# A change to a kernel

A Trainium2 kernel in raw Bass. Each change is traced through the code before it is run; then its result is given, and at the end why.

## The inputs

From the reference program:

~~~python
D_MODEL = 2048
BATCH = 1
SEQ = 256
DEPTH = 1
N_MIXERS = 4
MEM_LEN = 256
RMS_EPS = 1e-6
NEG = -1e30
BIG = 1e30
SSD_EXPAND = 2
SSD_D_INNER = SSD_EXPAND * D_MODEL
SSD_HEAD_DIM = 64
SSD_N_HEADS = SSD_D_INNER // SSD_HEAD_DIM
SSD_N_GROUPS = 8
SSD_HPG = SSD_N_HEADS // SSD_N_GROUPS
SSD_D_STATE = 128
SSD_CONV = 4
SSD_CHUNK = 128
SSD_CONV_DIM = SSD_D_INNER + 2 * SSD_N_GROUPS * SSD_D_STATE
SSD_IN_DIM = SSD_D_INNER + SSD_CONV_DIM + SSD_N_HEADS
NSA_HEAD_DIM = 128
NSA_N_HEADS = D_MODEL // NSA_HEAD_DIM
NSA_KV_GROUPS = 4
NSA_HPG = NSA_N_HEADS // NSA_KV_GROUPS
NSA_KV_DIM = NSA_KV_GROUPS * NSA_HEAD_DIM
NSA_CMP_BLOCK = 32
NSA_CMP_STRIDE = 16
NSA_CMP_HIDDEN = 256
NSA_SLC_BLOCK = 64
NSA_TOPK = 16
NSA_N_LOCAL = 2
NSA_WINDOW = 512
NSA_Q_BLOCK = 64
NSA_WIN_Q_BLOCK = 128
NSA_IN_DIM = NSA_N_HEADS * NSA_HEAD_DIM + 6 * NSA_KV_DIM + 3 * NSA_N_HEADS
SGU_CHUNK = 128
SGU_WIDTH = 2 * D_MODEL
SGU_GROUPS = 8
SGU_GROUP_DIM = SGU_WIDTH // SGU_GROUPS
XA_HEADS = 4
def setup_inputs(seed=0):
    out = dict(first_inputs(seed))
    for name, value in second_inputs(seed + 1).items():
        if name != "x":
            out[name + "_2"] = value
    return out
def setup_inputs(seed=0):
    import zlib
    import numpy as np
    out = dict(_drawn_inputs(seed))
    spreads = {}
    factors = {'ffn_conv_b': 3.42,
     'kv_norm_g_2': 8.0,
     'fgate_b_2': 64.0,
     'norm1_g_2': 5.354,
     'norm2_g_2': 8.0,
     'conv_b_2': 8.0,
     'final_g_2': 7.958}
    for name, (base, spread) in spreads.items():
        noise = np.random.default_rng([zlib.crc32(name.encode()), seed]).standard_normal(out[name].shape)
        drawn = base * np.exp(spread * noise) if base else spread * noise
        out[name] = __import__('jax').numpy.asarray(drawn.astype(out[name].dtype))
    for name, factor in factors.items():
        out[name] = (out[name] * factor).astype(out[name].dtype)
    return out
~~~

## The kernel

This version passes the check below. Parts that the changes do not touch are left out, as marked.

~~~python
from contextlib import ExitStack
import numpy as np
import concourse.bass as bass
from concourse import mybir
F32 = mybir.dt.float32
F32R = mybir.dt.float32r
ALU = mybir.AluOpType
ACT = mybir.ActivationFunctionType
AX_X = mybir.AxisListType.X
P = 128
L = 256
TT = L // P
D = 2048
KC = D // P
BLK = 512
# ... lines 16 to 19 left out
GROUPS, HPG, HD, NST = 8, 8, 64, 128
HEADS = GROUPS * HPG
DI = HEADS * HD
XS_COL, B_COL, C_COL, DT_COL = DI, 2 * DI, 2 * DI + GROUPS * NST, 2 * DI + 2 * GROUPS * NST
CONV_CH = (DI + 2 * GROUPS * NST) // P
SSD_TAPS = 4
# ... lines 26 to 28 left out
FC = F // P
FB = F // BLK
FFN_TAPS = 3
# ... lines 32 to 62 left out
U_SSD = 0
BCD = 2 * NST + HEADS
# ... lines 65 to 89 left out
N_X, N_Y, N_P1, N_H1, N_MEM, N_P2, N_H2, N_P3, N_1, N_CKV, N_2, N_FIN = range(12)
TRANSPOSED = [N_X, N_H1, N_MEM, N_H2, N_1, N_2]
BY_TILE = [N_H1, N_H2, N_1, N_2]
BY_GROUP = [N_X, N_MEM]
FIRST_TILE_ORDER = (1, 0, 2, 3)
FIRST_TILE_BANK = (1, 0, 2, 3)
# ... lines 96 to 101 left out
TURNED = [k for k, (_kind, _, _) in enumerate(IN2_UNITS) if _kind not in ("odd", "bv")]
# ... lines 103 to 118 left out
    use, n = {}, [0] * 4
    for name, i, b in order:
        use[name, i] = (b, n[b])
# ... lines 122 to 124 left out
T_PLAN = [("params0", (0, 0, 1, 0)), (N_X, (2,) * 4), ("params", (1, 1, 1, 0)),
# ... lines 126 to 133 left out
class Chain:
    def __init__(self, eng, sem):
        self.eng, self.sem, self.n, self.reg, self.per = eng, sem, 0, None, 0
    def __call__(self, ins):
        self.n += 1
        ins.then_inc(self.sem, 1)
        self.eng.wait_ge(self.sem, self.n if self.reg is None else self.reg * self.per + self.n)
# ... lines 141 to 150 left out
def program(nc, I, out):
    with ExitStack() as ctx:
        def sb(name, shape, dt=F32):
            return ctx.enter_context(nc.sbuf_tensor(name, shape, dt))
        def sem(name):
            return ctx.enter_context(nc.semaphore(name))
        hT = sb("hT", [P, KC, 2, L], F32R)
        hT_hi, hT_lo = hT[:, :, 0, :], hT[:, :, 1, :]
        raw = sb("raw", [P, 4, 4 * BLK])
        w_hi = sb("w_hi", [P, 4, 4 * BLK], F32R)
        w_lo = sb("w_lo", [P, 4, 4 * BLK], F32R)
# ... lines 162 to 257 left out
        PB = [ctx.enter_context(nc.psum_tensor(f"PB{k}", [P, BLK], F32)) for k in range(4)]
# ... lines 259 to 269 left out
        hi_ready, lo_ready = sem("hi_ready"), sem("lo_ready")
        quad_used = sem("quad_used")
        proj_evac = sem("proj_evac")
        tf = [sem(f"t{b}_full") for b in range(4)]
        te = [sem(f"t{b}_empty") for b in range(4)]
        xs_hi, xs_lo = sem("xs_hi"), sem("xs_lo")
        consts_ready, cols_ready = sem("consts_ready"), sem("cols_ready")
        rows0_landed, rows_landed = sem("rows0_landed"), sem("rows_landed")
# ... lines 278 to 283 stand in the diff
        ph_full = [sem(f"ph{b}_full") for b in range(4)]
        ph_empty = [sem(f"ph{b}_empty") for b in range(4)]
        bank_done, bank_squared = sem("bank_done"), sem("bank_squared")
        h_hi_done = sem("h_hi_done")
        exp_asked, exp_done = sem("exp_asked"), sem("exp_done")
        da_ready, acsT_ready, acsT_stored = sem("da_ready"), sem("acsT_ready"), sem("acsT_stored")
        acs_landed, diff_made, diff_ready = sem("acs_landed"), sem("diff_made"), sem("diff_ready")
        decay_ready, m_ready = sem("decay_ready"), sem("m_ready")
# ... lines 292 to 315 left out
        def quad(buf, j, n):
            return buf[:, j, :].rearrange("p (c n) -> p c n", c=4)[:, :, 0:n]
# ... lines 318 to 331 left out
        def col(name, k):
            return cols[:, bass.ds(k + COLS[name][0], 1)]
# ... lines 334 to 337 left out
        def keys(tt, causal=True):
# ... lines 339 to 341 left out
        ragged = [slice(0, P), slice(P, P + L)]
# ... lines 343 to 353 left out
        def h_bank(n, tt, b):
            if tt == 0 and n in BY_TILE:
                at = FIRST_TILE_BANK[b]
                return PB[at], ph_full[at], ph_empty[at], BY_TILE.index(n)
            if n in BY_GROUP:
                at, use = group_at(tt, b)
                return T[at], tf[at], te[at], TB[n][at] + use
            return T[b], tf[b], te[b], TB[n][b] + (tt if n not in BY_TILE else 0)
        def t_idx(n):
            return TRANSPOSED.index(n)
        def split_count(n, tt, b):
            if n in BY_GROUP:
                return 8 * t_idx(n) + 2 * b + tt + 1
            at = FIRST_TILE_ORDER.index(b) if tt == 0 and n in BY_TILE else b
            return 8 * t_idx(n) + 4 * tt + at + 1
# ... lines 369 to 382 left out
        def acc_landed(engine, k, unit, tt, nb):
            if tt == TT - 1 and nb == NB - 1:
                engine.wait_ge(quad_used, 4 * unit)
# ... lines 386 to 393 left out
        DOWN = {"wout": (U_WOUT, X_WOUT, DI // P // 4, bigc), "xo": (U_XO, X_XO, 1, xa_oT),
                "dn1": (U_DN1, X_DN1, FC // 4, bigc), "wo2": (U_WO2, X_WO2, KC // 4, mixT),
                "dn2": (U_DN2, X_DN2, FC // 4, bigc)}
        FFN = {1: (U_UP1, E_UP1, TB["up1"], "ffn_conv_w", "ffn_conv_b"),
# ... lines 398 to 407 left out
        def store_bank(engine, nb):
            s = slice(nb * BLK, (nb + 1) * BLK)
            engine.wait_ge(out_ready, nb)
            engine.dma_start(out[0, P:2 * P, s], tmp_big[:, 1, s]).then_inc(out_stored, 16)
        def gain_bank(engine, nb):
            s = slice(nb * BLK, (nb + 1) * BLK)
# ... lines 414 to 416 left out
        def _(sp):
            def load_up(q, w, c0, n, first=False, js=range(4)):
                for j in js:
                    if not first:
                        sp.wait_ge(lo_ready, q - 3 + j)
                    sp.dma_start(quad(raw, j, n), w[:, 4 * j:4 * j + 4, bass.ds(c0, n)]).then_inc(raw_landed[j], 16)
            def load_halves(q, w, c0):
                for j in range(4):
                    sp.wait_ge(lo_ready, q - 3 + j)
                    sp.dma_start(wide(raw, j), w[:, 8 * (j % 2):8 * (j % 2) + 8, bass.ds(c0 + 2 * NST * (j // 2), 2 * NST)])\
                        .then_inc(raw_landed[j], 16)
            def load_down(name):
                unit, _, n, _ = DOWN[name]
                def rows(q, chunk):
                    for j in range(4):
                        sp.wait_ge(lo_ready, q - 3 + j)
                        sp.dma_start(raw[:, j, :], down_w[name][:, bass.ds(chunk + j, 1), :].rearrange("p c n -> p (c n)"))\
# ... lines 434 to 444 left out
            def load_bcd(j):
                for c0, n, at, landed_at in ((B_COL, NST, 0, raw_landed), (C_COL, NST, NST, c_landed), (DT_COL, HEADS, 2 * NST, dt_landed)):
                    sp.dma_start(quad(raw, j, BCD)[:, :, at:at + n], w_ssd[:, 4 * j:4 * j + 4, c0:c0 + n]).then_inc(landed_at[j], 16)
            def load_x(j, tt, landed_at):
                at = slice(j * BLK, (j + 1) * BLK)
                sp.dma_start(xt[:, tt, at], I["x"][0, tt * P:(tt + 1) * P, at]).then_inc(landed_at, 16)
# ... lines 451 to 457 left out
            load_halves(4 * (U_SSD + 1), w_ssd, XS_COL)
            load_up(4 * (U_SSD + 2), w_ssd, 0, BLK)
            with nc.sync.Fori(2, GROUPS + 1) as g1:
                q = g1 * 12 + (4 * U_SSD - 12)
                for j in range(4):
                    sp.wait_ge(lo_ready, q - 3 + j)
                    for k in range(2):
                        sp.dma_start(quad(raw, j, 2 * NST)[:, :, k * NST:(k + 1) * NST],
# ... lines 466 to 476 left out
            for k, (kind, _, c) in enumerate(IN2_UNITS):
# ... lines 478 to 483 left out
                for j in range(4):
                    sp.wait_ge(lo_ready, 4 * U_ODD - 3 + j)
# ... lines 486 to 497 left out
        def _(pool):
# ... lines 499 to 538 left out
            def exponents(g):
# ... lines 540 to 542 left out
                for c in range(TT):
                    e = ssd_m[:, :, c * P:(c + 1) * P]
                    at_s = acs[:, c, bass.ds(g * HPG, HPG)].unsqueeze(2).broadcast_to([P, HPG, P])
                    ins = nc.gpsimd.tensor_tensor(e, e, at_s, ALU.subtract)
# ... lines 547 to 646 left out
        def _(act):
            def hi(q, land, j, n=4 * BLK, land_sem=None, first=False):
                act.wait_ge(land_sem or raw_landed[j], land)
                if not first:
                    act.wait_ge(quad_used, q - 3 + j)
                dst, src = (w_hi[:, j, :], raw[:, j, :]) if n == 4 * BLK else (quad(w_hi, j, n), quad(raw, j, n))
                nc.scalar.activation(dst, src, ACT.Copy).then_inc(hi_ready, 1)
# ... lines 654 to 656 left out
            def hi_bc(g, j):
                act.wait_ge(c_landed[j], g * 16 + 16)
                hi(g * 12 + 4 * U_SSD, g * 48 + landed(U_SSD), j, 2 * NST)
            def evac(q, pair, dst, norm, n=BLK, func=ACT.Copy, c0=0):
                act.wait_ge(rstd_done, nth(norm, TT - 1))
                act.wait_ge(quad_used, q + 4)
                for tt in range(TT):
                    ins = nc.scalar.activation(dst[:, tt, 0:n], PB[2 * pair + tt][:, c0:c0 + n], func, scale=rstd(norm)[:, tt:tt + 1])
# ... lines 665 to 667 left out
            def h_hi(n, tt, gain, k0, quads=None, banks=range(4)):
                for b in banks:
                    if quads is not None:
                        act.wait_ge(quad_used, quads + b)
                    bank, full, _, uses = h_bank(n, tt, b)
                    act.wait_ge(full, uses + 1)
                    for c in range(4):
                        k = 4 * b + c
                        ins = nc.scalar.activation(hT_hi[:, k, tt * P:(tt + 1) * P], bank[:, c * P:(c + 1) * P], ACT.Copy,
                                                   scale=col(gain, k0 + k))
                    ins.then_inc(h_hi_done, 1)
            def down_first(name, ready, js=range(4)):
                unit, _, _, src = DOWN[name]
                act.wait_ge(quad_used, 4 * unit - 3)
                for j in js:
                    ready(j)
                    nc.scalar.activation(hT_hi[:, j, :], src[:, j, :], ACT.Copy).then_inc(xs_hi, 1)
            def down_rest(name):
                unit, _, n, src = DOWN[name]
                with nc.scalar.Fori(0, n - 1) as i:
                    for j in range(4):
                        hi(i * 4 + 4 * (unit + 1), i * 16 + landed(unit + 1), j)
                        nc.scalar.activation(hT_hi[:, j, :], chunk(src, i * 4 + (4 + j)), ACT.Copy).then_inc(xs_hi, 1)
            def y_round(j, k):
                nc.scalar.activation(as_tokens(hT_hi[:, j, :]), y_tokens(chunk(bigc, k)), ACT.Copy, scale=col("ssd_norm_g", k))\
                    .then_inc(xs_hi, 1)
            def wout_first():
                act.wait_ge(quad_used, 4 * U_WOUT - 3)
# ... lines 696 to 703 left out
            def square_bank(n, tt, nb, src, scratch, each=None):
# ... lines 705 to 708 left out
                elif each is not None:
# ... lines 710 to 718 left out
            def after_down(unit, post, n, k, gain, k0, scratch=xn_big):
                if post is not None:
                    square_sums(post, k, unit, 0)
                hi_unit(unit, js=(0, 1))
                h_hi(n, 0, gain, k0, None, FIRST_TILE_ORDER[0:1])
                hi_unit(unit, js=(2,))
                if post is not None:
                    square_sums(post, k, unit, 1, (0,))
                act.wait_ge(quad_used, 4 * unit - 1)
                h_hi(n, 0, gain, k0, None, FIRST_TILE_ORDER[1:2])
                if post is not None:
                    square_sums(post, k, unit, 1, (1, 2, 3))
                act.wait_ge(quad_used, 4 * unit)
                h_hi(n, 0, gain, k0, None, FIRST_TILE_ORDER[2:3])
                hi_unit(unit, js=(3,))
                h_hi(n, 0, gain, k0, None, FIRST_TILE_ORDER[3:4])
                square_residual(n, k, 0, scratch)
                h_hi(n, 1, gain, k0, None, (0, 1))
                square_residual(n, k, 1, scratch)
                h_hi(n, 1, gain, k0, None, (2, 3))
            def hi_bcd(j):
# ... lines 740 to 745 stand in the diff
            act.wait_ge(pool_own, 2)
            nc.scalar.activation(mx[:, 0:1], ones[:, 0:1], ACT.Copy)
            act.wait_ge(cols_ready, 1)
            h_hi(N_X, 0, "norm_pre", 0, None, (0,))
# ... lines 750 to 758 stand in the diff
                evac(4 * U_SSD, 0, sp_tmp[0].rearrange("p (a h) -> p a h", a=TT), N_X, HEADS, c0=2 * NST)
                evac(4 * U_SSD, 0, u_bc0, N_X, 2 * NST)
            def time_steps_exp():
                act.wait_ge(small_landed, 48)
                nc.scalar.activation(a_log, a_log, ACT.Exp).then_inc(exp_done, 1)
                act.wait_ge(exp_asked, 1)
                nc.scalar.activation(sp_tmp[2], sp_tmp[2], ACT.Exp).then_inc(exp_done, 1)
# ... lines 766 to 768 left out
            def last_y_out():
                act.wait_ge(y_moved, 256 * (GROUPS - 1))
                for b in range(2):
                    act.wait_ge(tf[2 + b], tb[2 + b] + GROUPS + 1)
                    for c in range(2):
                        k = (GROUPS - 1) * 4 + (2 * b + c)
                        ins = nc.scalar.activation(y_tokens(bigc[:, k, :]), as_tokens(T2[2 + b][:, c, :]), ACT.Copy)
                    ins.then_inc(te[2 + b], 1)
            def half_low(q, pair, dst):
                act.wait_ge(quad_used, q)
                for f in range(2):
                    ins = nc.scalar.activation(dst[:, f, :], PB[2 * pair + f][:, L:2 * L], ACT.Copy)
                ins.then_inc(ssd_low, 1)
            def group(g, prev, nxt):
                q = g * 12 + 4 * U_SSD
                land = lambda k: g * 48 + landed(U_SSD + k)
# ... lines 785 to 793 left out
                else:
                    hi(q + 4, land(1), 0)
                    for tt in range(TT):
                        square(N_X, tt, xt[:, tt, :], xn_big[:, tt, :])
# ... lines 798 to 817 left out
                for k in range(2):
                    c = g + (32 + 8 * k)
                    ins = nc.scalar.activation(bc[:, k, :], u_bc[:, k, :] if prev else T2[0][:, k, :], ACT.Identity, bias=col("ssd_conv_b", c),
                                               scale=col("ssd_conv_w", c + (SSD_TAPS - 1) * CONV_CH))
# ... lines 822 to 832 left out
                for k in range(4):
                    c = g * 4 + k
                    ins = nc.scalar.activation(xc[:, k, :], u_xs[:, k, :], ACT.Identity, bias=col("ssd_conv_b", c),
                                               scale=col("ssd_conv_w", c + (SSD_TAPS - 1) * CONV_CH))
# ... lines 837 to 850 left out
                evac(q + 8, 1, zs, N_X, BLK, ACT.Silu)
# ... lines 852 to 858 left out
            after_down(U_XQ, N_P1, N_H1, 1, "norm_pre", KC)
            def hi_mem(b):
                for tt in range(TT):
                    h_hi(N_MEM, tt, "norm_mem", 0, 4 * U_XQ + 1, (b,))
            def square_mem():
                for tt in range(TT):
                    for k, half_ in enumerate(mem_cols[tt]):
                        at = TT * tt + k
                        act.wait_ge(mem_landed[tt], 32)
                        ins = nc.scalar.activation(xn_big[:, tt, k * 1024:(k + 1) * 1024], half_, ACT.Square, accum_out=ssq_parts[:, at:at + 1])
# ... lines 869 to 893 left out
            def prob_out(h):
                b = h % 2
                xa_full(act, b, 2 + h // 2)
                nc.scalar.activation(probT[h], T[b][:, :], ACT.Copy).then_inc(te[b], 1)
# ... lines 898 to 913 left out
            after_down(U_UP1, N_P2, N_H2, 2, "norm_pre", 2 * KC)
            def ffn(n, norm, down_name):
                unit, _, tb, cw, cb = FFN[n]
                m0 = (n - 1) * FB
                u0 = (n - 1) * (2 * FB - 1)
                def conv(i, dst, src, c0, tap):
                    for k in range(4):
                        c = i * 4 + k
                        ins = nc.scalar.activation(dst(c, k), src(k), ACT.Identity, bias=col(cb, c + c0),
                                                   scale=col(cw, c + (c0 + (FFN_TAPS - 1) * 2 * FC)))
                    ins.then_inc(tap, 1)
                def low_out(q, banks, dst):
                    act.wait_ge(quad_used, q + 4)
                    for f in range(4):
                        ins = nc.scalar.activation(dst[:, f, :], banks[f][:, L:2 * L], ACT.Copy)
# ... lines 929 to 946 left out
                def pair(i, first=False, last=False):
# ... lines 948 to 953 left out
                    if first:
                        evac(q, 0, u2[:, 0], norm)
# ... lines 956 to 977 left out
            def unit_evac(k):
                kind, half_, _ = IN2_UNITS[k]
# ... lines 980 to 988 left out
            def unit_low(k, a):
# ... lines 990 to 993 left out
                act.wait_ge(quad_used, 4 * (U_IN2 + k) + 2 * a + 2)
                for f in range(2):
                    ins = nc.scalar.activation(staged(k)[:, 2 * a + f, :], PB[2 * a + f][:, L:2 * L], ACT.Copy)
# ... lines 997 to 1003 left out
            def in2_copy(name, i, dst, src, func=ACT.Copy, scale=1.0):
                in2_full(act, name, i)
                nc.scalar.activation(dst, src, func, scale=scale).then_inc(te[in2_bank(name, i)], 1)
# ... lines 1007 to 1055 left out
            act.wait_ge(rstd_done, nth(N_FIN, 1))
            s = slice(0, 2 * BLK)
            nc.scalar.activation(tmp_big[:, 1, s], tmp_big[:, 1, s], ACT.Copy, scale=rstd(N_FIN)[:, 1:2]).then_inc(scaled_out, 1)
            act.wait_ge(scaled_out, 1)
            act.dma_start(out[0, P:2 * P, s], tmp_big[:, 1, s]).then_inc(out_stored, 16)
        @block.tensor
        def _(pe):
            def bank_free(b, uses):
# ... lines 1064 to 1080 stand in the diff
                            nc.tensor.matmul(o, h, wh[:, c, :], start=(j == first and c == 0), stop=False)
                            nc.tensor.matmul(o, h, wl[:, c, :], start=False, stop=False)
                            ins = nc.tensor.matmul(o, l, wh[:, c, :], start=False, stop=(j == last and c == 3))
                            if (c, t) in between:
                                between[c, t]()
                        if c in between:
                            between[c]()
                    return ins
                by_tile = norm is not None and norm[0] in BY_TILE
# ... lines 1090 to 1096 stand in the diff
                    for j in FIRST_TILE_ORDER:
                        split(0, j)
                        pe.wait_ge(lo_ready, q + j + 1)
                        products(j, (0,), FIRST_TILE_ORDER[0], FIRST_TILE_ORDER[3],
                                 {1 + b: lambda b=b: norm_transposes(norm[0], norm[1], 1, (b,)) for b in range(2)}
                                 if j == FIRST_TILE_ORDER[3] else {})
# ... lines 1103 to 1116 stand in the diff
                    if by_tile and j == 0:
                        norm_transposes(norm[0], norm[1], 1, (2, 3))
                    if after and j in after:
                        after[j]()
            def down(name, plan, then=None):
                unit, xi, n, _ = DOWN[name]
                def tile(j, tt, first, last, banks=range(NB)):
                    h, l = (t[:, j, tt * P:(tt + 1) * P] for t in (hT_hi, hT_lo))
                    for a, w in ((h, w_hi), (h, w_lo), (l, w_hi)):
                        for nb in banks:
                            ins = nc.tensor.matmul(acc[tt][nb][:, :], a, w[:, j, nb * BLK:(nb + 1) * BLK],
                                                   start=(first and j == 0 and a is h and w is w_hi),
                                                   stop=(last and j == 3 and a is l))
                    return ins
                def operands(q, xq, j):
                    pe.wait_ge(xs_lo, xq + j + 1)
                    pe.wait_ge(lo_ready, q + j + 1)
                def first_unit_in_parts(q, xq):
                    for part, (tt, banks, free, hooks) in enumerate(plan):
                        free()
                        for j in range(4):
# ... lines 1138 to 1140 left out
                            if part == len(plan) - 1:
                                ins.then_inc(quad_used, 1)
                            if j in hooks:
                                hooks[j]()
                def first_unit(q, xq, last):
                    for tt in range(TT):
                        for part, (banks, free, hooks) in enumerate(plan[tt]):
                            free()
                            for j in range(LAST_QUADS[tt] if last else 4):
# ... lines 1150 to 1152 left out
                                if tt == 1 and part == len(plan[tt]) - 1:
                                    ins.then_inc(quad_used, 1)
# ... lines 1155 to 1160 left out
                def last_unit(q, xq):
                    for tt in range(TT):
                        for j in range(LAST_QUADS[tt]):
# ... lines 1164 to 1166 left out
                            if tt == 1:
                                ins.then_inc(quad_used, 1)
                                turn_first(j)
                        by_bank(q, xq, tt, False)
                def turn_first(at):
                    if then is not None and at in FIRST_TILE_AT:
                        norm_transposes(then, xt, 0, (FIRST_TILE_AT[at],))
                def by_bank(q, xq, tt, first):
# ... lines 1175 to 1178 left out
                    for nb in range(NB):
                        end = tt == TT - 1 and nb == NB - 1
                        for j in quads:
                            ins = tile(j, tt, first, True, (nb,))
                            if j == 3:
                                ins.then_inc(quad_used if end else bank_done, 1)
# ... lines 1185 to 1188 left out
                else:
                    first_unit_in_parts(4 * unit, xi)
                    with nc.tensor.Fori(0, n - 2) as i:
                        for j in range(4):
                            operands(i * 4 + 4 * (unit + 1), i * 4 + (xi + 4), j)
                            tile(j, 0, False, False)
                            tile(j, 1, False, False).then_inc(quad_used, 1)
# ... lines 1196 to 1198 left out
            def by_tile(free0, free1):
# ... lines 1200 to 1203 left out
            def norm_transposes(n, src, tt, banks=range(4)):
                for b in banks:
                    bank, full, empty, uses = h_bank(n, tt, b)
                    if uses:
                        pe.wait_ge(empty, uses)
                    pe.wait_ge(x_new, x_count(BY_TILE.index(n) + 1, tt, max(b, FIRST_TILE_BANK[b]) if tt == 0 else b))
                    for c in range(4):
                        k = 4 * b + c
                        ins = nc.tensor.transpose(bank[:, c * P:(c + 1) * P], src[:, tt, k * P:(k + 1) * P], ident[:, :])
                    ins.then_inc(full, 1)
            def turn_group(n, b, tiles=range(TT)):
                for tt in tiles:
                    bank, full, empty, uses = h_bank(n, tt, b)
                    if n == N_X and b == 0:
                        pe.wait_ge(x0_landed[tt], 16)
                    elif n == N_X:
                        pe.wait_ge(x_landed[b], 32)
                    else:
                        pe.wait_ge(mem_landed[tt], 32)
                    if uses:
                        pe.wait_ge(empty, uses)
                    for c in range(4):
                        k = 4 * b + c
                        part = xt[:, tt, k * P:(k + 1) * P] if n == N_X else mem_cols[tt][b // 2][:, k % 8 * P:(k % 8 + 1) * P]
                        ins = nc.tensor.transpose(bank[:, c * P:(c + 1) * P], part, ident[:, :])
                    ins.then_inc(full, 1)
            def turn_block(b0, uses, stage):
                for b in range(2):
                    bank_free(b0 + b, uses[b])
# ... lines 1233 to 1241 left out
            def warm(n):
                for _ in range(n):
                    nc.tensor.matmul(T[3][:, 0:P], ident[:, :], ident[:, :], start=True, stop=True)
            warm(6)
            pe.wait_ge(rows0_landed, 16 * sum(r < FIRST_ROWS for _, _, r, _ in ROW_LOADS))
            nc.tensor.transpose(T[2][:, 0:FIRST_ROWS], rows[0:FIRST_ROWS, 0, :], ident[0:FIRST_ROWS, 0:FIRST_ROWS]).then_inc(tf[2], 1)
            def turn_other_rows():
                pe.wait_ge(rows_landed, 16 * sum(r >= FIRST_ROWS for _, _, r, _ in ROW_LOADS))
# ... lines 1250 to 1277 left out
            def half_unit(q, js, views, pair, after):
                k = 0
                for j in js:
                    wh, wl = views(j)
                    pe.wait_ge(lo_ready, q + j + 1)
                    for c in range(KC // len(js)):
                        both = hT[:, k, :, :].rearrange("p a t -> p (a t)")
                        for f in range(2):
                            s = slice(f * P, (f + 1) * P)
                            nc.tensor.matmul(PB[2 * pair + f][:, :], wh[:, c, s], both, start=(k == 0), stop=False)
                        for f in range(2):
                            s = slice(f * P, (f + 1) * P)
                            ins = nc.tensor.matmul(PB[2 * pair + f][:, 0:L], wl[:, c, s], hT_hi[:, k, :], start=False, stop=(k == KC - 1))
                        k += 1
                    ins.then_inc(quad_used, 1)
                    if j in after:
                        after[j]()
# ... lines 1295 to 1310 left out
            def diagonal(g):
                pe.wait_ge(m_ready, g + 1)
                pe.wait_ge(te[1], t1_back(g) + 1)
                for c in range(TT):
                    bank_free(2 + c, g + tb[2 + c])
                    for h in range(HPG):
                        for r in range(2):
                            rows_ = slice(r * HD, (r + 1) * HD)
# ... lines 1319 to 1326 left out
                turn_block(2, [tb[2 + b] + GROUPS for b in range(2)], yg)
            def group(g, prev):
                q = g * 12 + 4 * U_SSD
                late = (lambda f: lambda: f(g - 1)) if prev else (lambda f: lambda: None)
                if prev:
                    pe.wait_ge(xs_joined[1], g)
                    half_unit(q, range(4), lambda j: (quad(w_hi, j, 2 * NST), quad(w_lo, j, 2 * NST)), 0, {1: late(back_xs)})
                    pe.wait_ge(proj_evac, g + (E_Z - 1))
# ... lines 1335 to 1343 stand in the diff
                    pe.wait_ge(bc_joined, g)
                else:
                    pe.wait_ge(proj_evac, E_BC)
                half_unit(q + 4, (2, 3), both_wide, 0, {} if prev else {2: lambda: (cumulative_sums(), turn_bc0())})
                pe.wait_ge(xs_joined[0], g + 1)
                up(q + 8, 1, BLK, None, {0: lambda: cb_products(g)})
            group(0, False)
            with nc.tensor.Fori(1, GROUPS - 1) as g:
# ... lines 1352 to 1405 left out
            up(4 * U_XQ, 0, XW, None, {1: lambda: turn_group(N_MEM, 0), 3: lambda: (turn_group(N_MEM, 1), turn_group(N_MEM, 2))}, (N_H1, xt))
            up(4 * U_K, 1, XW, None, {1: lambda: turn_group(N_MEM, 3), 2: lambda: xa_turn(0, E_XQ, u2[:, 0])}, (N_MEM, None))
            up(4 * U_V, 0, XW, E_XQ, {0: lambda: xa_turn(1, E_K, u2[:, 1]), 1: xa_first_scores, 2: xa_next_scores, 3: xa_last_probs})
# ... lines 1409 to 1412 left out
            def up_turned(q, banks, free, after={}, uses=None):
                for j in range(4):
                    wh, wl = quad(w_hi, j, BLK), quad(w_lo, j, BLK)
                    pe.wait_ge(lo_ready, q + j + 1)
                    for c in range(4):
                        k = 4 * j + c
                        both = hT[:, k, :, :].rearrange("p a t -> p (a t)")
                        for f in range(4):
                            s = slice(f * P, (f + 1) * P)
# ... lines 1422 to 1424 left out
                            if uses is not None and k == KC - 1:
                                ins.then_inc(uses[f], 1)
                            ins = nc.tensor.matmul(banks[f][:, 0:L], wl[:, c, s], hT_hi[:, k, :], start=False, stop=(k == KC - 1))
                    ins.then_inc(quad_used, 1)
                    if j in after:
                        after[j]()
            def ffn(n, norm, down_name, done, then):
                unit, e0, tb, _, _ = FFN[n]
# ... lines 1433 to 1450 left out
                def val(i, after={}):
                    up_turned(i * 8 + 4 * (unit + 1), T, lambda f: bank_free(f, i + tb[f]), after, tf)
                def gate(i, free):
                    up_turned(i * 8 + 4 * unit, PB, free)
                up(4 * unit, 0, BLK, None, None, (norm, xt))
# ... lines 1456 to 1461 left out
                down(down_name, by_tile(lambda: pe.wait_ge(gate_bank_taken, g0 + 4 * (FB - 1)), lambda: banks_free(done)), then)
# ... lines 1463 to 1467 left out
            def turn_unit(k):
                pe.wait_ge(proj_evac, E_IN2 + k)
                for b in range(2):
                    bank = PB[2 * (k % 2) + b]
                    for c in range(2):
                        for tt in range(TT):
                            ins = nc.tensor.transpose(bank[:, c * L + tt * P:c * L + (tt + 1) * P],
# ... lines 1475 to 1486 left out
            def turn_uk(b):
                pe.wait_ge(uk_landed, 16)
                in2_empty("ukT", b)
                for h in (2 * b, 2 * b + 1):
                    for r in range(2):
                        at = 2 * (h % 2) + r
                        ins = nc.tensor.transpose(T[b][:, at * P:(at + 1) * P], w_uk[:, h, r * P:(r + 1) * P], ident[:, :])
# ... lines 1494 to 1517 left out
            def index_pair(n):
# ... lines 1519 to 1522 left out
                for tt in range(TT):
                    for b in range(2):
                        half_ = slice(b * ID, (b + 1) * ID)
# ... lines 1526 to 1584 left out
            for k, (kind, half_, _) in enumerate(IN2_UNITS):
                hooks = {j: lambda f=4 * k + j: attention(f) for j in range(4)}
                q = 4 * (U_IN2 + k)
                if k in HALVES:
                    for a in range(2):
# ... lines 1590 to 1595 left out
                        half_unit(q, (2 * a, 2 * a + 1), lambda j: (wide(w_hi, j), wide(w_lo, j)), a, hooks)
# ... lines 1597 to 1599 left out
                up(q, half_ if kind == "bv" else k, ODD if kind == "odd" else BLK, None, hooks, (N_1, xt) if k == 0 else None)
# ... lines 1601 to 1607 left out
        def _(dve):
# ... lines 1609 to 1614 left out
            def lo(q, j, n=4 * BLK):
                dve.wait_ge(hi_ready, q + j + 1)
                dst, src, h = (w_lo[:, j, :], raw[:, j, :], w_hi[:, j, :]) if n == 4 * BLK else \
                    (quad(w_lo, j, n), quad(raw, j, n), quad(w_hi, j, n))
                V.tensor_tensor(dst, src, h.bitcast(F32), ALU.subtract).then_inc(lo_ready, 1)
            def lo_unit(unit, n=4 * BLK, js=range(4)):
                for j in js:
                    lo(4 * unit, j, n)
# ... lines 1623 to 1632 left out
            def h_lo(n, tt, gain, k0, banks=range(4)):
                for b in banks:
                    bank, _, empty, _ = h_bank(n, tt, b)
                    dve.wait_ge(h_hi_done, split_count(n, tt, b))
                    for c in range(4):
                        k = 4 * b + c
                        s = slice(tt * P, (tt + 1) * P)
                        ins = V.scalar_tensor_tensor(hT_lo[:, k, s], bank[:, c * P:(c + 1) * P], col(gain, k0 + k),
                                                     hT_hi[:, k, s].bitcast(F32), ALU.mult, ALU.subtract)
                    ins.then_inc(empty, 1)
            def down_first(name, js=range(4)):
                _, xi, _, src = DOWN[name]
                for j in js:
                    dve.wait_ge(xs_hi, xi + j + 1)
                    V.tensor_tensor(hT_lo[:, j, :], src[:, j, :], hT_hi[:, j, :].bitcast(F32), ALU.subtract).then_inc(xs_lo, 1)
            def y_rest(j, k):
                for tt in range(TT):
                    ins = V.scalar_tensor_tensor(as_tokens(hT_lo[:, j, :])[:, tt], y_tokens(chunk(bigc, k))[:, tt], col("ssd_norm_g", k),
                                                 as_tokens(hT_hi[:, j, :])[:, tt].bitcast(F32), ALU.mult, ALU.subtract)
# ... lines 1652 to 1662 left out
            def down_rest(name):
                unit, xi, n, src = DOWN[name]
                with V.Fori(0, n - 1) as i:
                    for j in range(4):
                        lo(i * 4 + 4 * (unit + 1), j)
                        dve.wait_ge(xs_hi, i * 4 + (xi + 4 + j + 1))
                        V.tensor_tensor(hT_lo[:, j, :], chunk(src, i * 4 + (4 + j)), hT_hi[:, j, :].bitcast(F32), ALU.subtract)\
                            .then_inc(xs_lo, 1)
            def branch_mean(post, tt, scale):
                s1 = ssq(post)[:, tt:tt + 1]
                bank_sums(post, tt)
                if scale is not None:
                    own(V.tensor_tensor(s1, s1, scale[:, tt:tt + 1], ALU.mult))
                    own(V.tensor_tensor(s1, s1, scale[:, tt:tt + 1], ALU.mult))
                mean(post, tt, D)
            def branch_scaled(post, tt, k, banks):
                dve.wait_ge(gain_landed, 16 * k)
                marks = []
                for nb in banks:
                    s = slice(nb * BLK, (nb + 1) * BLK)
# ... lines 1683 to 1688 left out
            def branch_added(post, tt, scale, marks, third=None):
                r1 = rstd(post)[:, tt:tt + 1]
                dve.wait_ge(rstd_done, nth(post, tt))
                if scale is not None and tt == 0:
                    own(V.tensor_tensor(r1, r1, scale[:, tt:tt + 1], ALU.mult))
                for nb in range(NB):
                    s = slice(nb * BLK, (nb + 1) * BLK)
                    dve.wait_ge(dve_own, marks[nb])
                    V.scalar_tensor_tensor(xt[:, tt, s], tmp_big[:, tt, s], r1, xt[:, tt, s], ALU.mult, ALU.add).then_inc(x_new, 1)
                    if third is not None and nb == 2:
                        third()
            def product_added(tt, k, unit, src, third=None):
                for nb in range(NB):
                    s = slice(nb * BLK, (nb + 1) * BLK)
                    acc_landed(dve, k, unit, tt, nb)
                    V.tensor_tensor(xt[:, tt, s], acc[tt][nb][:, :], src[:, tt, s], ALU.add).then_inc(x_new, 1)
                    if third is not None and nb == 2:
                        third()
            def after_down(unit, k, post, scale, n, gain, k0):
                def scaled(tt, banks):
                    return [] if post is None else branch_scaled(post, tt, k, banks)
                def added(tt, marks, third=None):
                    if post is None:
                        product_added(tt, k, unit, xn_big, third)
                    else:
                        branch_added(post, tt, scale, marks, third)
                marks = scaled(0, range(NB))
                if post is not None:
                    branch_mean(post, 0, scale)
                added(0, marks)
                lo_unit(unit, js=(0, 1))
                h_lo(n, 0, gain, k0, FIRST_TILE_ORDER[0:1])
                marks = scaled(1, (0,))
                lo_unit(unit, js=(2,))
                h_lo(n, 0, gain, k0, FIRST_TILE_ORDER[1:2])
                marks += scaled(1, (1, 2, 3))
                h_lo(n, 0, gain, k0, FIRST_TILE_ORDER[2:3])
                lo_unit(unit, js=(3,))
                h_lo(n, 0, gain, k0, FIRST_TILE_ORDER[3:4])
                added(1, marks, lambda: h_lo(n, 1, gain, k0, (0,)))
                h_lo(n, 1, gain, k0, (1, 2, 3))
# ... lines 1730 to 1742 left out
                for k in range(terms - 1, 0, -1):
                    own(V.scalar_tensor_tensor(tmp[7], tmp[7], 1.0 / (2 * k + 1), tmp[6], ALU.add, ALU.mult))
                own(V.scalar_tensor_tensor(tmp[7], tmp[7], 1.0, tmp[5], ALU.add, ALU.mult))
                own(V.scalar_tensor_tensor(tmp[0], tmp[7], 2.0, tmp[1], ALU.mult, ALU.add))
            def tap(dst, src, shift, w):
                return V.scalar_tensor_tensor(dst[:, shift:L], src[:, 0:L - shift], w, dst[:, shift:L], ALU.mult, ALU.add)
            dve.wait_ge(tf[2], 1)
# ... lines 1750 to 1770 stand in the diff
                for b in range(2):
                    dve.wait_ge(tf[b], TB["params"][b] + 1)
                    c0 = P + b * BLK
                    n = min(BLK, NCOL - c0)
                    V.tensor_copy(cols[:, c0:c0 + n], T[b][:, 0:n]).then_inc(te[b], 1)
                dve.wait_ge(te[1], TB["params"][1] + 1)
                signal(cols_ready)
            def time_steps():
# ... lines 1779 to 1781 left out
                dve.wait_ge(rstd_done, nth(N_X, TT - 1))
                for tt in range(TT):
                    V.tensor_scalar(ssd_diag[:, tt, :], ident[:, :], rstd(N_X)[:, tt:tt + 1], None, ALU.mult)
# ... lines 1785 to 1790 left out
            def sums():
# ... lines 1792 to 1794 left out
                own(V.tensor_tensor(dte, T[2][:, 128:192], acs[:, 0, :], ALU.subtract))
# ... lines 1796 to 1820 left out
            def bc_taps(g, prev):
                dve.wait_ge(bc_tap, g + 1)
                for t in range(SSD_TAPS - 2, -1, -1):
                    for k in range(2):
                        ins = tap(bc[:, k, :], u_bc[:, k, :] if prev else T2[0][:, k, :], SSD_TAPS - 1 - t,
                                  col("ssd_conv_w", g + (32 + 8 * k + t * CONV_CH)))
# ... lines 1827 to 1829 left out
            def xs_taps(g):
                dve.wait_ge(xs_tap, g + 1)
                for t in range(SSD_TAPS - 2, -1, -1):
                    for k in range(4):
                        ins = tap(xc[:, k, :], u_xs[:, k, :], SSD_TAPS - 1 - t, col("ssd_conv_w", g * 4 + (k + t * CONV_CH)))
# ... lines 1835 to 1884 left out
            def group(g, prev, nxt):
                q = g * 12 + 4 * U_SSD
# ... lines 1887 to 1891 left out
                for j in range(4):
# ... lines 1893 to 1895 left out
                    if not prev:
                        if j == 0:
                            means(N_X, D)
# ... lines 1899 to 1943 left out
            after_down(U_XQ, 1, N_P1, rstd(N_Y), N_H1, "norm_pre", KC)
            def lo_mem(b):
                for tt in range(TT):
                    h_lo(N_MEM, tt, "norm_mem", 0, (b,))
# ... lines 1948 to 1952 left out
            def xa_turned(use, dst, scale):
                for b in range(2):
                    xa_full(dve, b, use)
                    V.tensor_scalar(dst[:, 2 * b:2 * b + 2, :], T2[b], scale, None, ALU.mult).then_inc(te[b], 1)
            for j in range(3):
                lo_unit(U_K, js=(j,))
                lo_mem(j)
            lo_unit(U_K, js=(3,))
            lo_mem(3)
            lo_unit(U_V, js=(0,))
# ... lines 1963 to 2001 left out
            def ffn(n, norm, down_name):
                unit, _, tb, cw, cb = FFN[n]
                m0, u0 = (n - 1) * FB, (n - 1) * (2 * FB - 1)
                def spread_rstd():
                    dve.wait_ge(rstd_done, nth(norm, TT - 1))
# ... lines 2007 to 2075 left out
            def unit_out(k):
                kind, half_, _ = IN2_UNITS[k]
# ... lines 2078 to 2282 left out
~~~

## The check

Each version is built for the chip and then run in the instruction-level simulator with its race detector on. The run must end, and the outputs must be finite and agree with the reference within bounds. A version can fail by a data race, a semaphore race, a deadlock, NaN or inf, wrong values, a read of memory that it has not written, or a refusal by the build. The simulator fills memory that was never written with NaN and refuses most reads of bytes that still belong to an earlier tile. The race detector takes semaphore waits and drains, with what follows from them, as order. Queue order serves between TensorE's matmuls and transposes, except in the row-tile case below; on another engine it does not order a compute instruction's write after an earlier compute instruction's read, whatever the distance. It also counts as data races, when nothing orders them, two engines on one PSUM bank and 32-partition quadrant, reads included; two matmuls from different row tiles of one tiling mode into one bank and quadrant; and two Pool instructions in which different Q7 cores both read or both write the same 16 partitions, the cores being counted from each operand's start partition. A wait on an engine's compute instruction covers its earlier compute instructions. Most reads of SBUF or PSUM bytes last written under another tensor's name are refused, padding included.

## Change 1, to the kernel above

~~~diff
--- before.py
+++ after.py
@@ -278,6 +278,7 @@
         x_landed = [sem(f"x_landed{b}") for b in range(NB)]
         x0_landed = [sem(f"x0_landed{tt}") for tt in range(TT)]
         part_hi, part_lo = sem("part_hi"), sem("part_lo")
+        x_lo_part = sem("x_lo_part")
         mem_landed = [sem(f"mem_landed{tt}") for tt in range(TT)]
         small_landed = sem("small_landed")
         sq_done, ms_done, rstd_done = sem("sq_done"), sem("ms_done"), sem("rstd_done")
@@ -740,6 +741,9 @@
                 act.wait_ge(c_landed[j], 16)
                 act.wait_ge(dt_landed[j], 16)
                 act.wait_ge(raw_landed[j], landed(U_SSD))
+                if j:
+                    nc.scalar.activation(quad(w_hi, j, BCD), quad(raw, j, BCD), ACT.Copy).then_inc(hi_ready, 1)
+                    return
                 for c in range(4):
                     nc.scalar.activation(quad(w_hi, j, BCD)[:, c], quad(raw, j, BCD)[:, c], ACT.Copy).then_inc(hi_ready if c == 3 else part_hi, 1)
             load_rows(act, True)
@@ -750,9 +754,9 @@
             hi_bcd(0)
             h_hi(N_X, 1, "norm_pre", 0, None, (0,))
             for j in range(1, 4):
+                hi_bcd(j)
                 for tt in range(TT):
                     h_hi(N_X, tt, "norm_pre", 0, None, (j,))
-                hi_bcd(j)
             tb = TB["ssd"]
             tb = TB["ssd"]
             def time_steps_out():
@@ -1064,17 +1068,22 @@
                 if not isinstance(uses, int) or uses:
                     pe.wait_ge(te[b], uses)
             def up(q, pair, n, evac_before, after=None, norm=None, inside={}, entry=False):
-                def part_ready(j, c):
+                def entry_ready(j, tt, c):
+                    if j == 0 and tt == 0:
+                        if c < 3:
+                            pe.wait_ge(part_lo, c + 1)
+                        else:
+                            pe.wait_ge(lo_ready, q + 1)
                     if c < 3:
-                        pe.wait_ge(part_lo, 3 * j + c + 1)
+                        pe.wait_ge(x_lo_part, 6 * j + 3 * tt + c + 1)
                     else:
-                        pe.wait_ge(lo_ready, q + j + 1)
+                        split(tt, j)
                 def products(j, tt, first=0, last=3, between={}):
                     wh, wl = quad(w_hi, j, n), quad(w_lo, j, n)
                     for c in range(4):
                         k = 4 * j + c
                         if entry:
-                            part_ready(j, c)
+                            entry_ready(j, tt[0], c)
                         for t in tt:
                             o = PB[2 * pair + t][:, 0:n]
                             h, l = (a[:, k, t * P:(t + 1) * P] for a in (hT_hi, hT_lo))
@@ -1090,7 +1099,7 @@
                 def split(tt, j):
                     _, _, empty, uses = h_bank(norm[0], tt, j)
                     pe.wait_ge(empty, uses + 1)
-                by_quad = norm is not None and norm[0] in BY_GROUP
+                by_quad = norm is not None and norm[0] in BY_GROUP and not entry
                 if evac_before is not None:
                     pe.wait_ge(proj_evac, evac_before)
                 if by_tile:
@@ -1103,14 +1112,17 @@
                 for j in range(4):
                     if by_quad:
                         split(0, j)
-                    if entry and j == 0:
-                        products(0, (0,), between={1: inside[0][0]})
-                        split(1, 0)
-                        products(0, (1,), between={1: inside[0][1]}).then_inc(quad_used, 1)
+                    if entry:
+                        if j:
+                            pe.wait_ge(lo_ready, q + j + 1)
+                        products(j, (0,), between=inside.get(j, {}))
+                        products(j, (1,)).then_inc(quad_used, 1)
+                        if j < 2:
+                            after[j]()
                         continue
                     if norm is not None:
                         split(1, j)
-                    if not by_tile and not entry:
+                    if not by_tile:
                         pe.wait_ge(lo_ready, q + j + 1)
                     ins = products(j, (1,) if by_tile else (0, 1), between=inside.get(j, {}))
                     ins.then_inc(quad_used, 1)
@@ -1335,9 +1347,8 @@
                 else:
                     turn_group(N_X, 0, (0,))
                     warm(7)
-                    up(q, 0, BCD, None, None, (N_X, None),
-                       {0: (lambda: turn_group(N_X, 0, (1,)), lambda: turn_group(N_X, 1)),
-                        **{j: {1: lambda b=j + 1: turn_group(N_X, b)} for j in (1, 2)}}, True)
+                    up(q, 0, BCD, None, {j: lambda b=j + 2: turn_group(N_X, b) for j in (0, 1)}, (N_X, None),
+                       {0: {1: lambda: turn_group(N_X, 0, (1,)), 3: lambda: turn_group(N_X, 1)}}, True)
                 both_wide = lambda j: (wide(w_hi, j), wide(w_lo, j))
                 half_unit(q + 4, (0, 1), both_wide, 1, {0: late(scan)} if prev else {0: turn_other_rows})
                 if prev:
@@ -1750,21 +1761,29 @@
             V.tensor_copy(cols[:, 0:FIRST_ROWS], T[2][:, 0:FIRST_ROWS]).then_inc(te[2], 1)
             dve.wait_ge(te[2], 1)
             signal(cols_ready)
-            def lo_bcd(j):
+            def lo_bcd0():
                 for c in range(4):
                     if c < 3:
-                        dve.wait_ge(part_hi, 3 * j + c + 1)
+                        dve.wait_ge(part_hi, c + 1)
                     else:
-                        dve.wait_ge(hi_ready, 4 * U_SSD + j + 1)
-                    V.tensor_tensor(quad(w_lo, j, BCD)[:, c], quad(raw, j, BCD)[:, c], quad(w_hi, j, BCD)[:, c].bitcast(F32), ALU.subtract)\
+                        dve.wait_ge(hi_ready, 4 * U_SSD + 1)
+                    V.tensor_tensor(quad(w_lo, 0, BCD)[:, c], quad(raw, 0, BCD)[:, c], quad(w_hi, 0, BCD)[:, c].bitcast(F32), ALU.subtract)\
                         .then_inc(lo_ready if c == 3 else part_lo, 1)
-            h_lo(N_X, 0, "norm_pre", 0, (0,))
-            lo_bcd(0)
-            h_lo(N_X, 1, "norm_pre", 0, (0,))
+            def x_lo(j, tt):
+                bank, _, empty, _ = h_bank(N_X, tt, j)
+                dve.wait_ge(h_hi_done, split_count(N_X, tt, j))
+                for c in range(4):
+                    k = 4 * j + c
+                    at = slice(tt * P, (tt + 1) * P)
+                    V.scalar_tensor_tensor(hT_lo[:, k, at], bank[:, c * P:(c + 1) * P], col("norm_pre", k), hT_hi[:, k, at].bitcast(F32),
+                                           ALU.mult, ALU.subtract).then_inc(empty if c == 3 else x_lo_part, 1)
+            x_lo(0, 0)
+            lo_bcd0()
+            x_lo(0, 1)
             for j in range(1, 4):
-                for tt in range(TT):
-                    h_lo(N_X, tt, "norm_pre", 0, (j,))
-                lo_bcd(j)
+                lo_unit(U_SSD, BCD, (j,))
+                for tt in range(TT):
+                    x_lo(j, tt)
             def other_cols():
                 dve.wait_ge(tf[2], TB["params"][2] + 1)
                 V.tensor_copy(cols[:, FIRST_ROWS:P], T[2][:, FIRST_ROWS:P]).then_inc(te[2], 1)
~~~

### Trace

1. Hunks in order.
 - Semaphores: adds `x_lo_part`.
 - `hi_bcd` on ScalarE: quad 0 keeps four chunk copies (three `part_hi`, one `hi_ready`); quads 1–3 become one copy with one `hi_ready`.
 - ScalarE entry loop: `hi_bcd(j)` moves ahead of the two `h_hi` calls of quad j.
 - `up` on TensorE: `part_ready` becomes `entry_ready`, which waits on `part_lo`, `lo_ready`, `x_lo_part` and `te`.
 - `by_quad` excludes `entry`.
 - Entry branch: handles all four quads, with `quad_used` once per quad and `after` for j < 2.
 - Caller: moves N_X transpose groups 1, 2 and 3.
 - VectorE: `lo_bcd0` for quad 0, `lo_unit` for quads 1–3, and `x_lo` in place of `h_lo`.

2. Is every count of `part_hi` and `part_lo` reachable?
 - With j = 0, ScalarE issues c = 0, 1, 2 to `part_hi` (1, 2, 3) and c = 3 to `hi_ready` (1).
 - `lo_bcd0` waits `part_hi` 1, 2, 3 and then `hi_ready` 4·0+1 = 1. It posts `part_lo` 1–3 and `lo_ready` 1.
 - TensorE asks for `part_lo` c+1 only when j = 0 and tt = 0, so at most 3.
 - The printed code has no other user. The counts agree.

3. Quads 1–3 of the weights.
 - ScalarE posts `hi_ready` 2, 3, 4, one per quad.
 - `lo_unit(U_SSD, BCD, (j,))` calls `lo(0, j, 320)`, which waits `hi_ready` j+1. BCD = 256+64 = 320 differs from 2048, so the `quad` views are taken, the same bytes that `hi_bcd` wrote.
 - It posts `lo_ready` j+1. After the entry both semaphores stand at 4, as before, so later units keep their offsets.
 - The three waits on `c_landed`, `dt_landed` and `raw_landed` still precede the single copy. Its operands are SBUF views with 4-byte dtypes and three dims, legal on ScalarE.

4. `x_lo_part` values. VectorE's order is (j, tt) = (0,0), (0,1), (1,0), (1,1) … (3,1), each giving three increments for c = 0..2, with c = 3 going to `empty`.
 - First trip (0,0): 1, 2, 3; TensorE asks 6·0+3·0+c+1 = 1, 2, 3.
 - (0,1): posts 4, 5, 6; asked 4, 5, 6.
 - Middle, (2,0): eight-group index 4, so 12 already posted and 13, 14, 15 next; asked 12+c+1.
 - Last, (3,1): posts 22, 23, 24; asked 18+3+c+1 = 22..24.
 - All increments come from one engine, in order, with no clear. No other increment can meet these waits.

5. c = 3 of a tile waits `split(tt, j)`, meaning `te` of that bank at `uses+1`. `x_lo` raises that `empty` on its fourth instruction, as `h_lo` did. Does `split` exist when called? It is defined after `products` but inside `up`, before the loop that calls it, and `norm` is `(N_X, None)`. The name resolves.

6. Do the products read finished operands?
 - hT_lo column k = 4j+c, tile tt is written by the `x_lo` instruction that posts the very value awaited.
 - hT_hi of that tile was written by ScalarE. `x_lo` waits `h_hi_done` at `split_count` = 2j+tt+1, and ScalarE issues `h_hi` as (0,0), (0,1), (1,0)…, so counts 1..8 match. ScalarE's write therefore precedes VectorE's instruction and TensorE's wait.
 - w_hi and w_lo: for j = 0, tt = 0, each chunk has its own wait; tile 1 follows on the same engine. For j ≥ 1, `pe.wait_ge(lo_ready, q + j + 1)` comes first, and `lo` had itself waited on ScalarE's copy.
 - No operand is read early.

7. Transposes and deadlock. TensorE's order is now:
 - group 0 tile 0, `warm(7)`
 - quad 0 tile 0 c = 0, 1; group 0 tile 1; c = 2, 3; group 1
 - quad 0 tile 1; group 2
 - quad 1; group 3
 - quads 2 and 3

 Hooks: `inside.get(0)` holds keys 1 and 3, which match `if c in between`; quads 1–3 get `{}`. `after` has keys 0 and 1 with b = 2 and 3.
 - Could `h_hi(N_X, 0, …, (1,))` wait for a transpose that TensorE holds back? Group 1 follows only quad 0 tile 0. That tile needs x_lo(0,0) and `lo_bcd0`, which need group 0 tile 0 and DMAs. Then x_lo(0,1) needs group 0 tile 1, already issued.
 - Quad 1 needs `lo_ready` 2. `lo_unit` for j = 1 comes after x_lo(0,1) and needs `hi_bcd(1)`, placed after h_hi(0,1). Neither needs group 2.
 - Quad 2 needs `lo_ready` 3, behind x_lo(1,·), then group 2, issued after quad 0. Quad 3 needs `lo_ready` 4, behind x_lo(2,·), then group 3, issued after quad 1.
 - Every needed transpose stands ahead of its consumer.

8. Can an earlier transpose overwrite a live T bank? `group_at` is left out, so the bank is not known. `turn_group` still waits `empty` at `uses` before writing, and the order of turns (0/0, 0/1, 1, 2, 3) is unchanged, as are the use numbers. Releases come from VectorE's first copy into `cols` and from x_lo of earlier groups, which need only transposes already issued, so even the least favourable bank map yields no cycle. `x_lo` reads the bank after `h_hi_done`; ScalarE has finished with that whole 512-column bank by then, so the two engines do not collide there.

9. PSUM accumulation. Tile 0 accumulates in PB[0] and tile 1 in PB[1]; `start` is set at j = 0, c = 0 of each and `stop` at j = 3, c = 3. The hooks write T banks, so a transpose's clearing of `has_written`, which the Trainium skill limits to its own bank and quadrants, leaves PB sums alone.

10. Weight reuse. `quad_used` is posted once per quad on the last matmul of tile 1, which follows tile 0's; the Trainium skill states that matmuls complete in program order. ScalarE's next `hi` into that quad waits for it. SP's reload of raw waits `lo_ready` 1+j; for quad 0 that follows all four subtractions, and those follow the copies. Nothing is overwritten early.

11. Dropping `entry` from `by_quad` removes an early `split(0, j)`; `entry_ready` waits the same count at c = 3. N_MEM's call has `entry=False`, so it keeps both splits and `lo_ready`. That path is unchanged.

12. `x_lo` operands: one PSUM tensor, one SBUF tensor and a [P, 1] column, all starting at partition 0, written to SBUF as F32R. These are the operands `h_lo` used; the columns were copied before `cols_ready` behind a `te[2]` wait. The form is legal.

13. No fault was found. The riskiest new access is TensorE's read of hT_lo after a partial count; it closes with `pe.wait_ge(x_lo_part, 6 * j + 3 * tt + c + 1)`, whose values match VectorE's order exactly. The remaining doubt lies in the unprinted bank map and load order. The forecast is a pass.

Verdict before the run: it passes the check (chance of passing: 88 in 100).

### Result

The version passed the check. It also gave the right result on a Trainium2 chip.

## Why change 1 passed

A near version failed with a data race:

~~~text
PsumBankConflict: PSUM bank conflict (core 0): DVE READ(T0) and the earlier Activation READ(T0) both use PSUM bank 4, partitions 0-31, and nothing orders them: the earlier instruction is Activation instruction #7 and engine DVE is only synchronized with Activation instructions through #4.
Prior Instruction I-1075 : ACT Activation out=[dt.float32r@hT_set+1536:[[8192, 128], [1, 128]]] in=[dt.float32@T0_set+384:[[512, 128], [1, 128]], 0, dt.float32@cols_set+3:[[1072, 128], [1, 1]], 0] func=ActivationFunctionType.Copy  update:S[h_hi_done]++1
[cut]
~~~

From that version to this one (the hunks that bear on the fault; 2 others are left out):

~~~diff
--- before.py
+++ after.py
@@ -279,5 +279,5 @@
         x0_landed = [sem(f"x0_landed{tt}") for tt in range(TT)]
         part_hi, part_lo = sem("part_hi"), sem("part_lo")
-        x_hi_part, x_lo_part = sem("x_hi_part"), sem("x_lo_part")
+        x_lo_part = sem("x_lo_part")
         mem_landed = [sem(f"mem_landed{tt}") for tt in range(TT)]
         small_landed = sem("small_landed")
@@ -750,19 +750,12 @@
             act.wait_ge(pool_own, 2)
             nc.scalar.activation(mx[:, 0:1], ones[:, 0:1], ACT.Copy)
-            def x_hi(j, tt):
-                bank, full, _, uses = h_bank(N_X, tt, j)
-                act.wait_ge(full, uses + 1)
-                for c in range(4):
-                    k = 4 * j + c
-                    nc.scalar.activation(hT_hi[:, k, tt * P:(tt + 1) * P], bank[:, c * P:(c + 1) * P], ACT.Copy, scale=col("norm_pre", k))\
-                        .then_inc(h_hi_done if c == 3 else x_hi_part, 1)
             act.wait_ge(cols_ready, 1)
-            x_hi(0, 0)
+            h_hi(N_X, 0, "norm_pre", 0, None, (0,))
             hi_bcd(0)
-            x_hi(0, 1)
+            h_hi(N_X, 1, "norm_pre", 0, None, (0,))
             for j in range(1, 4):
                 hi_bcd(j)
                 for tt in range(TT):
-                    x_hi(j, tt)
+                    h_hi(N_X, tt, "norm_pre", 0, None, (j,))
             tb = TB["ssd"]
             tb = TB["ssd"]
@@ -1778,9 +1772,6 @@
             def x_lo(j, tt):
                 bank, _, empty, _ = h_bank(N_X, tt, j)
+                dve.wait_ge(h_hi_done, split_count(N_X, tt, j))
                 for c in range(4):
-                    if c < 3:
-                        dve.wait_ge(x_hi_part, 6 * j + 3 * tt + c + 1)
-                    else:
-                        dve.wait_ge(h_hi_done, split_count(N_X, tt, j))
                     k = 4 * j + c
                     at = slice(tt * P, (tt + 1) * P)
~~~

The easiest place to break is the PSUM bank that two engines read. ScalarE rounds a transposed tile out of it into `hT_hi`, and VectorE then reads the same four chunks for `hT_lo`. Both use one bank and the same partitions, and ScalarE does not wait for VectorE between its chunks, so per-chunk progress towards TensorE is safe here only if VectorE starts after ScalarE's last chunk.

`dve.wait_ge(h_hi_done, split_count(N_X, tt, j))` stands before the chunk loop of `x_lo`. `h_hi` raises `h_hi_done` once, on its fourth activation, so the wait covers all four reads. Only VectorE's own completions are split into `x_lo_part` and `empty`, and TensorE meets the `x_lo_part` counts in order, 1 to 24.

The near version raised `x_hi_part` after each of the first three activations, and `x_lo` waited chunk by chunk. The message shows the result: VectorE reads T0 while synchronized only through Activation #4, and Activation #7, still unordered, reads `T0_set+384` into `hT_set+1536`. That is chunk 3 of tile 0 in quad 0. VectorE's read is likely chunk 0's.

The message states the deciding rule, applied bank-wide even to reads of different columns. The Trainium skill's PSUM page agrees: ScalarE and VectorE reads of one bank and quadrant collide on trn2. In the kernel before the change, `h_lo` had the same whole-tile wait.

The trace in hindsight. The forecast was right. Step 8 decided it: it saw that `x_lo` reads the bank after `h_hi_done` and that ScalarE has finished with the whole 512-column bank by then. This is the ordering the near version lacked. Step 4's counts recompute correctly, 1 to 24, and step 6's `split_count` values run 1 to 8. Step 7's order of transposes matches the hooks. Step 8's freedom from a cycle rested on the left-out `group_at`, argued for any map; the pass settles that doubt for this map. Step 12 took the columns as copied in time, though the column layout is left out; the pass supports it. The chip run gave the right result too.

To carry over. When a handoff between ScalarE and VectorE through one PSUM bank is split into chunks, check that the second engine still waits for the first engine's last access to that bank and quadrant, even if both only read and the columns differ.
